# A change to a kernel

A Trainium2 kernel in raw Bass. Each change is traced through the code before it is run; then its result is given, and at the end why.

## The inputs

From the reference program:

~~~python
D_MODEL = 1024
BATCH = 1
SEQ = 512
DEPTH = 4
DEC_BATCH = 8
DEC_SEQ = 8
PAST_LEN = 1024
PAGE_SIZE = 128
N_MIXERS = 3
N_A_LAYERS = (DEPTH + 2) // 3
N_B_LAYERS = (DEPTH + 1) // 3
N_C_LAYERS = DEPTH // 3
A_HEAD = 64
A_HEADS = D_MODEL // A_HEAD
A_DECAY_LORA = 64
A_ICLR_LORA = 64
A_GATE_LORA = 128
A_GN_EPS = 64e-5
A_N_MIX = 6
B_HEAD = 64
B_HEADS = D_MODEL // B_HEAD
Q_BLOCK = 128
C_WIDTH = 3
D_FF = 2816
FFN_WIDTH = 3
RMS_EPS = 1e-6
POOL_NUM = 5
POOL_DEN = 4
kernel_name = "hybrid_rwkv7_fox_shortconv_convffn_step"
~~~

The reference program's inputs, by name, type and shape:

~~~text
x_prompt: float32 [1, 512, 1024]
x_sample: float32 [8, 8, 1024]
state_wkv: float32 [2, 8, 16, 64, 64]
state_shift: float32 [2, 8, 1024]
cache_k: float32 [1, 80, 128, 16, 64]
cache_v: float32 [1, 80, 128, 16, 64]
cache_logf: float32 [1, 80, 128, 16]
state_conv_mix: float32 [1, 8, 2, 1024]
state_conv_ffn: float32 [4, 8, 2, 2816]
page_table: int32 [8, 8]
norm_mix_g: float32 [4, 1024]
norm_ffn_g: float32 [4, 1024]
a_mu: float32 [2, 6, 1024]
a_w_rkv: float32 [2, 3, 1024, 1024]
a_w0: float32 [2, 1024]
a_w1: float32 [2, 1024, 64]
a_w2: float32 [2, 64, 1024]
a_a0: float32 [2, 1024]
a_a1: float32 [2, 1024, 64]
a_a2: float32 [2, 64, 1024]
a_g1: float32 [2, 1024, 128]
a_g2: float32 [2, 128, 1024]
a_k_k: float32 [2, 1024]
a_k_a: float32 [2, 1024]
a_r_k: float32 [2, 16, 64]
a_lnx_g: float32 [2, 1024]
a_lnx_b: float32 [2, 1024]
a_w_out: float32 [2, 1024, 1024]
b_w_in: float32 [1, 1024, 4112]
b_f_bias: float32 [1, 16]
b_q_norm_g: float32 [1, 64]
b_k_norm_g: float32 [1, 64]
b_w_out: float32 [1, 1024, 1024]
c_w_in: float32 [1, 1024, 3072]
c_conv_w: float32 [1, 3, 1024]
c_w_out: float32 [1, 1024, 1024]
f_w_up: float32 [4, 1024, 5632]
f_conv_w: float32 [4, 3, 2816]
f_conv_b: float32 [4, 2816]
f_w_down: float32 [4, 2816, 1024]
~~~

## The kernel

This version passes the check below. Parts that the changes do not touch are left out, as marked.

~~~python
from contextlib import ExitStack
import numpy as np
import concourse.bass as bass
from concourse import mybir
F32 = mybir.dt.float32
F32R = mybir.dt.float32r
I32 = mybir.dt.int32
ALU = mybir.AluOpType
ACT = mybir.ActivationFunctionType
AX = mybir.AxisListType
P = 128
D = 1024
KD = D // P
TP = 512
NS, TS = 8, 8
TSN = NS * TS
T = TP + TSN
# ... lines 18 to 33 left out
        self.at = at
    def take(self, n):
        at = self.at
# ... lines 37 to 39 left out
    cols, at = {}, 0
# ... lines 41 to 54 left out
    where, at = {}, 0
# ... lines 56 to 71 left out
    where, at = {}, 0
# ... lines 73 to 78 left out
def build_program(nc, I, O, mixers=MIXERS):
# ... lines 80 to 82 left out
    with ctx:
        m = Map((nc.sbuf_base + 31) // 32 * 32)
        def at(name, shape, dt, offset):
            return nc.alloc_sbuf_tensor_at(name, [P] + list(shape), dt, offset=offset)
        def sb(name, shape, dt=F32):
            return at(name, shape, dt, m.take(4 * int(np.prod(shape))))
        def sem(name):
            return ctx.enter_context(nc.semaphore(name))
        x = sb("x", [KD, T])
        xh_at = m.at
        xh, xl = sb("xh", [KD, T], F32R), sb("xl", [KD, T], F32R)
        raw = sb("raw", [RAWS, CH, P])
        wh, wl = sb("wh", [SPL, CH, P], F32R), sb("wl", [SPL, CH, P], F32R)
        con = sb("con", [NCON])
        ones, ident, heads = (con[:, CONS[k][0]:CONS[k][0] + P] for k in ("ones", "ident", "heads"))
        par = sb("par", [NPAR])
        qg8 = sb("qg8", [1])
        gneps = sb("gneps", [1])
        eps, warm, free = sb("eps", [1]), sb("warm", [1]), sb("free", [32])
        big = m.at
        f = Map(big)
        at_hh, at_hl = f.take(4 * KF * T), f.take(4 * KF * T)
        hh, hl = at("hh", [KF, T], F32R, at_hh), at("hl", [KF, T], F32R, at_hl)
        misc = f.at
        gate = at("gate", [2, GW], F32, f.take(8 * GW))
        conv = at("conv", [2, GW], F32, f.take(8 * GW))
        hf = at("hf", [T], F32, f.take(4 * T))
        sq = at("sq", [2, T], F32, f.take(8 * T))
        at_rstd = f.take(4 * T)
        rstd = at("rstd", [T], F32, at_rstd)
        co = at("co", [KF, 2 + 2 * NS], F32, f.take(4 * KF * (2 + 2 * NS)))
        cs = at("cs", [KF, 2 * NS], F32, f.take(4 * KF * 2 * NS))
        rs2 = at("rs2", [T], F32, f.take(4 * T))
        assert f.at <= nc.sbuf_usable_end, (f.at, nc.sbuf_usable_end)
        b = Map(big)
        qk = at("qk", [2 * KD, T], F32, b.take(8 * KD * T))
        vg = at("vg", [2 * KD, T], F32, b.take(8 * KD * T))
        lf = at("lf", [T], F32, b.take(4 * T))
        nlf = at("nlf", [TP], F32, b.take(4 * TP))
        fq = at("fq", [4, 16], F32, b.take(4 * 64))
# ... lines 123 to 128 stand in the diff
        sc = at("sc", [2, 2, TP], F32, b.take(16 * TP))
        pt = at("pt", [2, 4, P], F32, b.take(8 * TP))
        vts = at("vts", [2, 4, P], F32, b.take(8 * TP))
        at_pm = b.take(4 * (8 * P + TSN))
        pm, lfp = at("pm", [8 * P + TSN], F32, at_pm), at("lfp", [8, NS, 16], F32, at_pm)
        pts = at("pts", [9, P], F32, b.take(36 * P))
        qz = at("qz", [KD, 32], F32, b.take(128 * KD))
        om = at("om", [4, 64], F32, b.take(1024))
        nfn = at("nfn", [16, TS], F32, b.take(4 * P))
        zn = at("zn", [16, TS], F32, b.take(512))
        fn, hsel = at("fn", [16], F32, b.take(64)), at("hsel", [16], F32, b.take(64))
        fqn = at("fqn", [NS], F32, b.take(32))
        assert b.at <= nc.sbuf_usable_end, (b.at, nc.sbuf_usable_end)
        kv_ = Map(xh_at)
        vp = at("vp", [KR, D], F32, kv_.take(4 * KR * D))
        ft = at("ft", [8 * P], F32, kv_.take(32 * P))
        vtn = at("vtn", [D], F32, kv_.take(4 * D))
        sel = at("sel", [16, TS], F32, kv_.take(4 * P))
        assert kv_.at <= xh_at + 8 * KD * T
        def flat3(t):
            return t[:].rearrange("p a b -> p (a b)")
        a = Map(big)
        rkv = at("rkv", [3 * KD, T], F32, a.take(12 * KD * T))
        at_xn, at_dx = a.take(4 * KD * T), a.take(4 * KD * T)
        xn, dx = at("xn", [KD, T], F32, at_xn), at("dx", [KD, T], F32, at_dx)
        la = at("la", [T], F32, at_rstd)
        sg = at("sg", [T], F32, a.take(4 * T))
        sho = at("sho", [KD, 1 + NS], F32, a.take(4 * KD * (1 + NS)))
        shi = at("shi", [KD, NS], F32, a.take(4 * KD * NS))
        wkvo = at("wkvo", [KD, 64], F32, a.take(2048))
        w2s = at("w2s", [P], F32, a.take(512))
        scan0 = at("scan0", [TP], F32, a.take(4 * TP))
        knt, gvt = at("knt", [80], F32, a.take(320)), at("gvt", [80], F32, a.take(320))
        half16 = at("half16", [2 * KD], F32, a.take(64))
        xta, xtb = at("xta", [5, T], F32, misc), at("xtb", [3, T], F32, at_rstd + 4 * T)
        omu = at("omu", [KD], F32, a.take(4 * KD))
        olo, ohi = at("olo", [KD, T], F32R, big), at("ohi", [KD, T], F32R, big + 4 * KD * T)
# ... lines 166 to 196 left out
        ps = ctx.enter_context(nc.psum_tensor("ps", [P, 8 * 512], F32))
# ... lines 198 to 209 left out
        s_sq, s_squ = sem("s_sq"), sem("s_squ")
# ... lines 211 to 216 left out
        (b_hsq, b_hsm, b_hrt, b_hrc, b_hn, b_f, b_ft, b_fe, b_nl, b_pr, b_ms, b_pg, b_lfp, b_out, b_vtp, b_vts,
         b_s, b_c, b_mx, b_ex, b_rc, b_nm, b_tp, b_pt, b_pv, b_og, b_pre, b_ff, b_zn, b_qb, b_sl, b_ks, b_vu, b_nc, b_nx,
         b_nb, b_sex, b_src, b_ptp, b_pts, b_vs, b_pn, b_stp, b_ogs, b_oxh, b_oxl) = (
            sem("b_" + k) for k in (
                "hsq hsm hrt hrc hn f ft fe nl pr ms pg lfp out vtp vts s c mx ex rc nm tp pt pv og pre ff zn qb sl ks "
                "vu nc nx nb sex src ptp pts vs pn stp ogs oxh oxl").split())
# ... lines 223 to 232 left out
        plan, c, n = {}, 0, 0
# ... lines 234 to 236 left out
        for layer, (kind, idx) in enumerate(mixers):
# ... lines 238 to 247 left out
            for name, nch, ntile in names:
# ... lines 249 to 256 left out
                plan[layer, name] = ph
                c, n = c + nch, n + ntile
        NCHUNK = c
        n_norm, row0, raw_norm, in_place = {}, {}, {}, {}
        q = r0 = 0
        for layer, (kind, _) in enumerate(mixers):
# ... lines 263 to 273 left out
            if kind == "b":
                in_place[layer] = len(in_place)
# ... lines 276 to 279 left out
        def norm_behind(layer, name):
            nxt = (layer, "ffn") if name == "out" else (layer + 1, "mix")
            if nxt not in raw_norm:
                return None
            return PC["gm" if nxt[1] == "mix" else "gf", nxt[0]], raw_norm[nxt]
        def turns(n):
            return n // 2 + 1
        row_end = {idx: plan[layer, "v"].c0 + KD for layer, (kind, idx) in enumerate(mixers) if kind == "a"}
# ... lines 288 to 307 left out
        def split_hi(act, c, i=0, step=0):
# ... lines 309 to 313 left out
            act.activation(wh[:, c % SPL], raw[:, c % RAWS], ACT.Copy).then_inc(s_hi, 1)
        def split_lo(dve, c, i=0, step=0):
# ... lines 316 to 318 left out
            dve.tensor_tensor(wl[:, c % SPL], raw[:, c % RAWS], wh[:, c % SPL].bitcast(F32),
                              ALU.subtract).then_inc(s_lo, 1)
# ... lines 321 to 344 left out
        def norm_act(act, q, to):
            act.activation(warm[:], eps[:], ACT.Sqrt)
            act.wait_ge(s_squ, KD + q * (2 + KD))
            act.activation(to[:], pst(STAT), ACT.Sqrt, bias=eps[:], scale=1.0 / D).then_inc(s_rs, 1)
        def raw_hi(act, g, k, i=0):
# ... lines 350 to 352 left out
            act.activation(xh[:, bass.ds(i * 4 + k, 1)], x[:, bass.ds(i * 4 + k, 1)], ACT.Copy,
                           scale=par[:, bass.ds(i * 4 + gain + k, 1)]).then_inc(s_gh, 1)
        def raw_lo(dve, g, k, i=0):
# ... lines 356 to 359 left out
            dve.scalar_tensor_tensor(xl[:, bass.ds(i * 4 + k, 1)], x[:, bass.ds(i * 4 + k, 1)],
                                     par[:, bass.ds(i * 4 + gain + k, 1)],
                                     xh[:, bass.ds(i * 4 + k, 1)].bitcast(F32), ALU.mult, ALU.subtract)\
# ... lines 363 to 383 left out
        def no_squares(act, ph):
            act.wait_ge(s_squ, squ0(ph.res))
            act.activation(sq[:, 1], con[:, 0:T], ACT.Copy, scale=0.0).then_inc(s_sq, 1)
        def res_act(act, ph, per, g=None, place=None, lead=None, opened=False):
            r = ph.res
            if not opened:
                no_squares(act, ph)
            for i in rounds(act, 2, ph, place is not None or lead is not None):
                for j in range(4):
                    if lead is not None and i * 4 + j == 0:
                        lead()
                    for e in range(per - 1):
                        split_hi(act, ph.c0 + per * j + e + 2, i, 4 * per)
                    if place is not None and i * 4 + j == KD - 1:
                        for k in range(KD - 1):
                            act.wait_ge(s_gu, place * (KD - 1) + k + 1)
                            raw_hi(act, g, k)
                    n = ph.n0 + j
                    act.wait_ge(s_ev[n % 2], i * 2 + turns(n) + 1)
                    act.wait_ge(s_squ, i * 4 + squ0(r) + j + 1)
                    act.activation(sq[:, j % 2:j % 2 + 1], x[:, bass.ds(i * 4 + j, 1)], ACT.Square)\
                        .then_inc(s_sq, 1)
                    if g is not None and (place is None or i * 4 + j == KD - 1):
                        raw_hi(act, g, j, i)
                    split_hi(act, ph.c0 + per * j + per + 1, i, 4 * per)
# ... lines 409 to 426 left out
        def res_pe(pe, ph, per, rh, rl, ready, row_ready=None, g=None, place=None, lead=None, before_sums=None, part_ready=None):
            r = ph.res
            parts = down_chunks() if per > 1 else [(0, CH)]
            if lead is None:
                add_squares(pe, 1, sq0(r) + 1, start=True)
            if ready:
                pe.wait_ge(*ready)
            for i in rounds(pe, 2, ph, place is not None or lead is not None):
                for j in range(4):
                    opens = lead is not None and i * 4 + j == 0
                    used = s_gu if place is not None and i * 4 + j == KD - 1 else None
                    for e, (k0, nk) in enumerate(parts):
                        if part_ready is not None and j == 0:
                            pe.wait_ge(part_ready[0], part_ready[1] + k0 + nk)
                        chunk_mm(pe, ph.c0 + per * j + e, ph.n0 + j, rh, rl, k0, nk, e == 0, e == per - 1,
                                 i, 4 * per, 4, row_ready if j == 0 else None, used, lead if opens else None)
                    if opens:
                        before_sums()
                        add_squares(pe, 1, sq0(r) + 1, start=True)
                    pe.wait_ge(s_sq, i * 4 + sq0(r) + 1 + j)
                    for a in range(2):
                        mm = pe.matmul(pst(STAT, a * HT, (a + 1) * HT), ones,
                                       sq[:, (j + 1) % 2, a * HT:(a + 1) * HT], start=False, stop=False)
                    mm.then_inc(s_squ, 1)
            if g is None:
                last_squares(pe, r)
        def first_chunk(pe, c, n, q, e):
# ... lines 454 to 456 left out
            chunk_mm(pe, c, n, xh, xl, row_ready=(s_gl, KD * e + 1), between=between)
# ... lines 458 to 465 left out
        def up_act(act, layer):
            ph = plan[layer, "up"]
            fb, fw, up = PC["fb", layer], PC["fw", layer], conv0[layer, "up"]
            with act.Fori(0, KF // 2) as i:
                for u in range(2):
# ... lines 471 to 480 left out
                    act.activation(hh[:, bass.ds(i * 2 + u, 1)], one(hf[:]), ACT.Copy).then_inc(s_hh, 1)
        def up_dve(dve, layer):
            ph = plan[layer, "up"]
            fw, up = PC["fw", layer], conv0[layer, "up"]
            with dve.Fori(0, KF // 2) as i:
                for u in range(2):
# ... lines 487 to 510 left out
                    dve.tensor_tensor(hl[:, bass.ds(i * 2 + u, 1)], one(hf[:]),
                                      hh[:, bass.ds(i * 2 + u, 1)].bitcast(F32),
                                      ALU.subtract).then_inc(s_hl, 1)
        def conv_pool(pool, layer, name, e):
            ph, r0, load = plan[layer, name], conv0[layer, name], hist_of[layer, name]
# ... lines 516 to 534 left out
        def convmix_act(act, layer):
            ph, fw, r0 = plan[layer, "in"], PC["cw", 0], conv0[layer, "in"]
            with act.Fori(0, 2) as i:
                for j in range(4):
# ... lines 539 to 542 left out
                    act.activation(conv[:, u, 2:GW], gate[:, u, 0:GW - 2], ACT.Copy,
# ... lines 544 to 546 left out
                    act.activation(hh[:, bass.ds(i * 4 + j, 1)], one(hf[:]), ACT.Copy).then_inc(s_hh, 1)
        def convmix_dve(dve, layer):
            ph, fw, r0 = plan[layer, "in"], PC["cw", 0], conv0[layer, "in"]
            with dve.Fori(0, 2) as i:
                for j in range(4):
# ... lines 552 to 582 left out
                    dve.tensor_tensor(hl[:, bass.ds(i * 4 + j, 1)], one(hf[:]),
                                      hh[:, bass.ds(i * 4 + j, 1)].bitcast(F32), ALU.subtract).then_inc(s_hl, 1)
        def rows_pe(pe, ph, q, e, per):
            for c in range(per):
                if c == 0:
                    first_chunk(pe, ph.c0, ph.n0, q, e)
                else:
                    chunk_mm(pe, ph.c0 + c, ph.n0 + c, xh, xl)
            with pe.Fori(0, ph.nch // per - 1) as i:
                for c in range(per, 2 * per):
                    chunk_mm(pe, ph.c0 + c, ph.n0 + c, xh, xl, i=i, cstep=per, nstep=per)
        def bank(n, w=512):
# ... lines 595 to 598 left out
        def a_norm_act(act, layer, j):
            q = n_norm[layer, "mix"]
            act.activation(warm[:], eps[:], ACT.Sqrt)
            act.wait_ge(s_squ, KD + q * (2 + KD))
            act.activation(rstd[:], pst(STAT), ACT.Sqrt, bias=eps[:], scale=1.0 / D).then_inc(s_rs, 1)
# ... lines 604 to 620 left out
        def differences(dve, j):
            for k in range(KD):
                dve.wait_ge(a_xn, KD * j + k + 1)
                dve.tensor_tensor(dx[:, k, 1:T], xn[:, k, 0:T - 1], xn[:, k, 1:T], ALU.subtract).then_inc(a_dx, 1)
# ... lines 625 to 627 left out
            dve.tensor_tensor(dx[:, :, TP:T].rearrange("p k (s t) -> p k s t", t=TS)[:, :, :, 0], shi[:],
                              starts[:, :, :, 0], ALU.subtract).then_inc(a_dx, 1)
# ... lines 630 to 656 left out
        def low_row(dve, layer, n, k):
            dve.wait_ge(s_xh, row0[layer, "mix"] + n * KD + k + 1)
            dve.tensor_tensor(xl[:, k], mixed(n, k), xh[:, k].bitcast(F32), ALU.subtract).then_inc(s_xl, 1)
# ... lines 660 to 673 left out
        def mix_rows_act(act, layer, j, n):
            r0 = row0[layer, "mix"] + n * KD
            for k in range(KD if n == 0 else 0):
                act.wait_ge(a_xn, KD * j + k + 1)
                act.activation(mixed(0, k), xn[:, k], ACT.Copy, scale=omu[:, k:k + 1]).then_inc(a_om, 1)
            for k in range(KD):
# ... lines 680 to 682 left out
                elif n:
                    before = plan[layer, MIX[n - 1][0]]
                    act.wait_ge(s_mm, before.c0 + before.nch)
                act.activation(xh[:, k], mixed(n, k), ACT.Copy).then_inc(s_xh, 1)
        def mixes(eng, layer, j, mix_rows, chunk, prep_piece, rows_too=None):
            mix_rows(eng, layer, j, 0)
            for n, (name, _) in enumerate(MIX):
                ph = plan[layer, name]
# ... lines 691 to 710 left out
        def mix_chunk_act(act, j, ph, n, name, k):
# ... lines 712 to 718 left out
            elif name == "a1":
                op = act.activation(la[64:P], pst(m_ % 2)[64:P], ACT.Copy)
            else:
# ... lines 722 to 726 left out
                op = act.activation(rkv[:, "rkv".index(name) * KD + k], pst(m_ % 2), ACT.Copy)
# ... lines 728 to 742 left out
        def mix_pe(pe, layer, j, n):
            name = MIX[n][0]
            ph = plan[layer, name]
            r0 = row0[layer, "mix"] + n * KD
            for k in range(ph.nch):
                chunk_mm(pe, ph.c0 + k, ph.n0 + k, xh, xl, row_ready=(s_xl, r0 + 1) if k == 0 else None,
# ... lines 749 to 766 left out
            def at(self, first):
                return slice(first + self.c, first + self.c + 1)
# ... lines 769 to 838 left out
        def row_hi(act, j, n):
            act.wait_ge(a_ga, NF * j + n + 1)
            act.activation(ohi[:, n, 0:TP], rkv[:, n, 0:TP], ACT.Copy).then_inc(a_gh, 1)
        def row_lo(dve, j, n):
            dve.wait_ge(a_gh, NF * j + n + 1)
            dve.tensor_tensor(olo[:, n, 0:TP], rkv[:, n, 0:TP], ohi[:, n, 0:TP].bitcast(F32), ALU.subtract)\
# ... lines 845 to 996 left out
        def gn_sums(act, G):
            act.wait_ge(a_gq, G.cnt(1, 1))
            if G.prompt:
                b_, v_ = (t.rearrange("p (b h) -> p b h", h=16)[:, :, 2 * G.c:2 * G.c + 2]
                          for t in (bank(G.gb, 64), gvt[:, 0:64]))
                act.activation(v_, b_, ACT.Copy).then_inc(a_ge, 1)
            else:
                act.activation(gvt[0:TSN, 64:80], bank(G.gb)[0:TSN, 64:80], ACT.Copy).then_inc(a_ge, 1)
        def prep_act(act, B, G, k):
# ... lines 1006 to 1029 left out
            if k == 8:
                after(act, a_bk, B.cnt(2, 0))
                act.wait_ge(a_cs, B.cnt(1, 1))
                act.activation(pinv[:, 0], csum[:, 0], ACT.Exp, scale=DECAY).then_inc(a_ex, 1)
                act.wait_ge(a_cm, B.cnt(1, 1))
                act.activation(pprev[:, 0], pprev[:, 0], ACT.Exp, scale=-DECAY).then_inc(a_ex, 1)
            if k == 18:
                after(act, a_s, B.tile(NCK, 1 - NCK))
                act.activation(slots[B.s]["p"][:], csum[:, 0], ACT.Exp, scale=-DECAY).then_inc(a_ex, 1)
        def prep_pool(pool, B, G, k):
# ... lines 1040 to 1046 left out
            if k == 5:
                after(pool, a_ar, B.cnt(2, 0))
                after(pool, a_cs, B.cnt(1, 1))
                pool.tensor_tensor(pprev[:, 0], csum[:, 0], zz0, ALU.subtract).then_inc(a_cm, 1)
# ... lines 1051 to 1189 left out
        def inv_act(act, B, k, part):
            sl, inv, of = slots[B.s], steps_of(B.prompt), slice(4 * part, 4 * part + 4)
            for name in rounds_of(B.prompt)[k]:
                _, _, bk, how, _, to, _ = inv[name]
                if how == "copy":
# ... lines 1195 to 1197 left out
                    act.activation(sl[to][:, of], half_of(bk, part), ACT.Copy).then_inc(a_e, 1)
# ... lines 1199 to 1268 left out
        def chain_act(act, B, g, part):
            sl, n = slots[B.s], B.tile(NCK, g + 1)
            if part == 0:
                act.wait_ge(a_cx, n)
                act.activation(xb[:], bank(6, CT), ACT.Copy).then_inc(a_xe, 1)
            if part == 1:
                act.wait_ge(a_cu, n)
                act.activation(ust[:], bank(6)[:, 2 * CT:3 * CT], ACT.Copy).then_inc(a_ue, 1)
            if part == 2:
                act.wait_ge(a_cs2, n)
                to = sst[:, (g + 1) % 2:(g + 1) % 2 + 1] if g < NCK - 1 else wkvo[:, B.at(0)]
                act.activation(to, bank(6)[:, CT:2 * CT].unsqueeze(1), ACT.Copy, scale=sl["p"][:, g, CT - 1:CT])\
                    .then_inc(a_s, 1)
                if g == NCK - 1:
                    act.wait_ge(a_co, n)
                    act.activation(B.row(rkv, 0), bank(4).rearrange("p (c t) -> p c t", t=CT), ACT.Copy)\
# ... lines 1285 to 1400 left out
        def seq_dve(dve, j, B):
# ... lines 1402 to 1426 left out
            dve.tensor_tensor(olo[:, :, TP:T], rows_[0], ohi[:, :, TP:T].bitcast(F32), ALU.subtract).then_inc(a_gl, 1)
            add_states(6)
            add_states(7)
        def seq_act(act, j, B):
            last = Bat(j, KD - 1, 7)
            act.wait_ge(a_qx, 2 * j + 1)
            act.activation(xtq[:, 0, 0:4], pair_cols(0, 0), ACT.Copy).then_inc(a_qxt, 1)
# ... lines 1434 to 1436 left out
            act.activation(xtq[:, 0, 4:8], pair_cols(1, 0), ACT.Copy).then_inc(a_qxt, 1)
# ... lines 1438 to 1441 left out
            act.activation(flat(usq[:, 0]), bank(3), ACT.Copy).then_inc(a_qus, 1)
            act.wait_ge(a_qo, j + 1)
            for n in range(2):
                oe = act.activation(rkv[:, 4 * n:4 * n + 4, TP:T], pair_cols(n, 1), ACT.Copy)
# ... lines 1446 to 1452 left out
            act.activation(ohi[:, :, TP:T], rkv[:, 0:KD, TP:T], ACT.Copy).then_inc(a_gh, 1)
# ... lines 1454 to 1470 left out
        def a_pe(pe, layer, j):
            for n in range(len(MIX)):
                mix_pe(pe, layer, j, n)
            for n in range(2):
                last = plan[layer, MIX[-1][0]].n0 + KD - 1 - n
# ... lines 1476 to 1482 left out
            res_pe(pe, plan[layer, "out"], 1, ohi, olo, None, None, norm_behind(layer, "out"), None,
                   lead, before_sums)
        def a_act(act, layer, j):
# ... lines 1486 to 1501 left out
            res_act(act, plan[layer, "out"], 1, norm_behind(layer, "out"), None, states_out)
            act.wait_ge(a_out, 64 * (j + 1))
        def a_dve(dve, layer, j):
# ... lines 1505 to 1510 left out
            res_dve(dve, plan[layer, "out"], 1, norm_behind(layer, "out"), None, True)
        def a_pool(pool, layer, j):
            pool.wait_ge(s_mm, plan[layer, MIX[-1][0]].c0 + 1)
# ... lines 1514 to 1518 left out
        def proj_act(act, layer):
            ph = plan[layer, "qkvg"]
            for u in range(NQ):
# ... lines 1522 to 1524 left out
                act.activation(qn[:, u % 2], qk[:, u], ACT.Square).then_inc(b_hsq, 1)
# ... lines 1526 to 1529 left out
                act.activation(rn[:, u % 2], pst(3), ACT.Sqrt, bias=eps[:], scale=1.0 / 64).then_inc(b_hrt, 1)
                if u >= KD:
                    act.wait_ge(s_ev[(n + 1) % 2], turns(n + 1) + 1)
                    act.activation(vg[:, u], vg[:, u], ACT.Sigmoid)
        def proj_dve(dve, layer):
            ph = plan[layer, "qkvg"]
            def head_norm(u):
                g = qg8[:] if u < KD else par[:, PC["kg", 0]:PC["kg", 0] + 1]
                dve.wait_ge(b_hrt, u + 1)
                dve.reciprocal(rn[:, u % 2], rn[:, u % 2]).then_inc(b_hrc, 1)
                dve.wait_ge(b_hrc, u + 1)
                dve.scalar_tensor_tensor(qk[:, u], qk[:, u], g, rn[:, u % 2], ALU.mult, ALU.mult).then_inc(b_hn, 1)
            for u in range(NQ):
                c, n = ph.c0 + 2 * u, ph.n0 + 2 * u
                dve.wait_ge(s_mm, c + 1)
                dve.tensor_tensor(qk[:, u], pst(n % 2), rstdb[:], ALU.mult).then_inc(s_ev[n % 2], 1)
                split_lo(dve, c + 2)
                if u:
                    head_norm(u - 1)
                dve.wait_ge(s_mm, c + 2)
                dve.tensor_tensor(vg[:, u], pst((n + 1) % 2), rstdb[:], ALU.mult).then_inc(s_ev[(n + 1) % 2], 1)
                split_lo(dve, c + 3)
            head_norm(NQ - 1)
        def proj_pe(pe, layer):
            ph = plan[layer, "qkvg"]
            for u in range(NQ):
                c, n = ph.c0 + 2 * u, ph.n0 + 2 * u
                if u == 0:
                    first_chunk(pe, c, n, n_norm[layer, "mix"], raw_norm[layer, "mix"])
                else:
                    chunk_mm(pe, c, n, xh, xl)
                chunk_mm(pe, c + 1, n + 1, xh, xl)
                pe.wait_ge(b_hsq, u + 1)
                if u:
                    pe.wait_ge(b_hrt, u)
                for a in range(2):
                    mm = pe.matmul(pst(3, a * HT, (a + 1) * HT), heads, qn[:, u % 2, a * HT:(a + 1) * HT],
                                   start=True, stop=True)
                mm.then_inc(b_hsm, 1)
        def forget_act(act, layer):
# ... lines 1570 to 1575 stand in the diff
            act.wait_ge(b_f, 1)
            act.activation(t, lf[0:16], ACT.Abs).then_inc(b_f, 1)
            act.wait_ge(b_f, 2)
            act.activation(t, t, ACT.Exp, scale=-1.0).then_inc(b_f, 1)
            act.wait_ge(b_f, 3)
            act.activation(t, t, ACT.Ln, bias=1.0).then_inc(b_f, 1)
            act.wait_ge(b_ft, 5)
            act.activation(fq[:].rearrange("p a b -> p (a b)"), bank(4, 64), ACT.Copy, scale=-1.0).then_inc(b_fe, 1)
            act.wait_ge(b_ft, 6)
            act.activation(nlf[64:80], bank(7)[64:80], ACT.Copy).then_inc(b_nl, 1)
        def forget_dve(dve, layer):
            ph = plan[layer, "f"]
            dve.wait_ge(s_mm, ph.c0 + 1)
            dve.tensor_tensor(lf[0:16], pst(ph.n0 % 2)[0:16], rstdb[0:16], ALU.mult).then_inc(s_ev[ph.n0 % 2], 1)
            split_lo(dve, ph.c0 + 2)
            dve.memset(nlf[:], 0.0)
            dve.memset(rn[0:16, 0], 1.0).then_inc(b_pr, 1)
            dve.wait_ge(b_f, 4)
            dve.scalar_tensor_tensor(lf[0:16], lf[0:16], 0.0, qn[0:16, 0], ALU.min, ALU.subtract).then_inc(b_pr, 1)
            dve.wait_ge(b_pr, 2)
            dve.tensor_tensor_scan(nlf[0:16], rn[0:16, 0, 0:TP], lf[0:16, 0:TP], 0.0, ALU.mult, ALU.subtract)\
                .then_inc(b_pr, 1)
            dve.wait_ge(b_ft, 5)
            dve.tensor_copy(col[0:TSN, 32:48], bank(3)[0:TSN, 0:16]).then_inc(b_fe, 1)
        def forget_pe(pe, layer):
            ph = plan[layer, "f"]
            chunk_mm(pe, ph.c0, ph.n0, xh, xl)
            pe.wait_ge(b_pr, 3)
            for n in range(4):
                pe.transpose(bank(4)[:, 16 * n:16 * n + 16], nlf[0:16, n * P:(n + 1) * P],
                             ident[0:16, 0:16]).then_inc(b_ft, 1)
            pe.transpose(bank(3)[0:TSN, 0:16], lf[0:16, TP:T], ident[0:16, 0:16]).then_inc(b_ft, 1)
            pe.matmul(bank(7)[64:80], ident[0:16, 0:16], nlf[0:16], start=True, stop=True).then_inc(b_ft, 1)
        NU = 4 * KD
        ORDER = [0, 1, 2, 3]
        def unit_of(U):
            return U // 4, ORDER[U % 4]
        def ccol(k):
# ... lines 1614 to 1637 left out
        def load_keys(sp, s, g):
            load_pair(sp, s, g, kp, I["cache_k"].rearrange("g p k r -> g p (k r)"), b_kd, b_ks)
        def load_values(sp, s, g):
            load_pair(sp, s, g, vp, I["cache_v"], b_vd, b_vu)
        def fox_sp(sp, layer, done):
            first, last = plan[layer, "qkvg"].c0 + 2 * KD, plan[layer, "out"].c0 + SPL + RAWS
            weights_in(sp, done, first + RAWS)
            sp.wait_ge(s_mm, plan[layer, "qkvg"].c0 + 1)
# ... lines 1646 to 1657 left out
            sp.wait_ge(s_mm, plan[layer, "f"].c0 + 1)
# ... lines 1659 to 1666 left out
        def prompt_scores(pe, U):
# ... lines 1668 to 1673 left out
            for h, r in enumerate(half):
                pe.matmul(bank(h, nk), qk[r, i, n * P:nk], qk[r, KD + i, 0:nk], start=True, stop=False)
# ... lines 1676 to 1696 left out
        def prompt_values(pe, U):
            i, n = unit_of(U)
            pe.wait_ge(b_pt, 2 * U + 4)
            if U % 4 == 0:
                pe.wait_ge(b_og, i + 1)
# ... lines 1702 to 1707 left out
        def sample_keys(pe, s, g):
# ... lines 1709 to 1726 left out
            mm.then_inc(b_ks, 1)
        def sample_new_keys(pe, s):
            pe.wait_ge(b_pts, 3 * s + 3)
            for b_ in range(2):
                for a_ in range(4):
                    n = 2 * a_ + b_
                    pe.matmul(bank(7, TSN)[quad(a_)], qz[:, n], qk[:, KD + n, TP:T], start=(b_ == 0), stop=False,
# ... lines 1734 to 1737 left out
            mm.then_inc(b_nc, 1)
# ... lines 1739 to 1749 left out
        def sample_values(pe, s, g):
# ... lines 1751 to 1754 left out
            if g == 0:
                pe.wait_ge(b_ogs, s + 1)
# ... lines 1757 to 1776 left out
        def fox_pe(pe):
# ... lines 1778 to 1797 left out
            for i in range(NS + 1):
# ... lines 1799 to 1804 left out
                    if u == 2:
                        if i < NS:
                            sample_keys(pe, i, 1)
                        if s >= 0:
                            sample_turn(pe, s, 2)
                    if u == 3:
                        if i < NS:
                            sample_keys(pe, i, 2)
                        if s >= 0:
                            sample_values(pe, s, 2)
                def b_piece(u):
                    if u == 0 and s >= 0:
                        sample_turn(pe, s, 0)
                    if u == 1 and s >= 0:
                        sample_turn(pe, s, 1)
                        sample_values(pe, s, 0)
                    if u == 2 and s >= 0:
                        sample_values(pe, s, 1)
                    if u == 3:
                        if s >= 0:
                            sample_values(pe, s, 3)
                            sample_new_values(pe, s)
                        if i < NS:
                            sample_keys(pe, i, 3)
                            sample_new_keys(pe, i)
                for u in range(4):
                    U = 4 * i + u
                    if U + 1 < NU:
                        prompt_scores(pe, U + 1)
                    if U < NU:
                        prompt_turn(pe, U, 0)
                    a_piece(u)
                    if U < NU:
                        prompt_turn(pe, U, 1)
                    b_piece(u)
                    if U < NU:
                        prompt_values(pe, U)
# ... lines 1842 to 1848 stand in the diff
            def values(i):
                act.wait_ge(b_vtp, i + 1)
                act.activation(vts_of(i).rearrange("p a b -> p (a b)"), bank(2), ACT.Copy).then_inc(b_vts, 1)
            def exp(U, h):
                _, n = unit_of(U)
                nk = (n + 1) * P
                act.wait_ge(b_mx, U + 1)
                if U >= 2:
                    act.wait_ge(b_tp, 2 * U - 2)
                act.activation(sc[:, U % 2, h, 0:nk], bank(h, nk), ACT.Exp, bias=ucol(U, 2)[:, h:h + 1],
                               accum_out=ucol(U, 3)[:, h:h + 1]).then_inc(b_ex, 1)
            def turn(U, h):
                _, n = unit_of(U)
                act.wait_ge(b_tp, 2 * U + h + 1)
                act.activation(pt[:, h, 0:n + 1].rearrange("p a b -> p (a b)"), bank(2, (n + 1) * P), ACT.Copy)\
                    .then_inc(b_pt, 1)
            def sample_exp(s):
                act.wait_ge(b_nb, s + 1)
                act.activation(pm[:], ps[:, 2560:2560 + 8 * P + TSN], ACT.Exp, bias=col[:, 49:50],
                               accum_out=col[:, 50:51]).then_inc(b_sex, 1)
            def sample_turn_act(s, r):
                act.wait_ge(b_ptp, 3 * s + r + 1)
                if r < 2:
                    op = act.activation(pts[:, 4 * r:4 * r + 4].rearrange("p a b -> p (a b)"), bank(7), ACT.Copy)
                else:
                    op = act.activation(pts[0:TSN, 8], bank(7, P)[0:TSN], ACT.Copy)
                op.then_inc(b_pts, 1)
            values(0)
            exp(0, 0)
            exp(0, 1)
            act.wait_ge(b_pre, 4)
            act.activation(vtn[0:TSN], ps[0:TSN, 2560:2560 + D], ACT.Copy).then_inc(b_f, 1)
            for i in range(NS + 1):
# ... lines 1882 to 1905 stand in the diff
                dve.memset(ones512, 1.0).then_inc(b_ff, 1)
                dve.wait_ge(b_ff, 1)
                dve.wait_ge(b_pre, 1)
                dve.tensor_tensor_scan(ft[:, 0:512], ones512, bank(5), 0.0, ALU.mult, ALU.subtract).then_inc(b_ff, 1)
                dve.wait_ge(b_ff, 2)
                dve.wait_ge(b_pre, 2)
                dve.tensor_tensor_scan(ft[:, 512:1024], ones512, bank(6), ft[:, 511:512], ALU.mult, ALU.subtract)\
                    .then_inc(b_ff, 1)
                dve.wait_ge(b_ff, 3)
                dve.tensor_scalar(hsel[:], ccol("h16"), ft[:, 1023:1024], -1.0, ALU.mult, ALU.mult).then_inc(b_ff, 1)
            def sample_newest():
                dve.wait_ge(b_pre, 3)
                dve.tensor_copy(fn[0:TSN], bank(4)[0:TSN, 128:144]).then_inc(b_zn, 1)
                dve.wait_ge(b_zn, 1)
                dve.tensor_tensor(zn[0:TSN], fn[0:TSN].unsqueeze(2).to_broadcast([TSN, 16, TS]),
                                  ccol("qm")[0:TSN].unsqueeze(1).to_broadcast([TSN, 16, TS]), ALU.mult)\
                    .then_inc(b_zn, 1)
                dve.wait_ge(b_pre, 5)
                dve.tensor_copy(fqn[:], bank(4)[:, 160:168]).then_inc(b_zn, 1)
            def maxima(U):
                i, n = unit_of(U)
                f = fq[:, n, 2 * i:2 * i + 2]
                dve.wait_ge(b_s, U + 1)
                dve.tensor_reduce(ucol(U, 0), raw_scores((n + 1) * P), AX.X, ALU.max, negate=True).then_inc(b_c, 1)
                dve.wait_ge(b_c, 2 * U + 1)
                dve.tensor_tensor(ucol(U, 1), ucol(U, 0), f, ALU.subtract).then_inc(b_c, 1)
                dve.wait_ge(b_c, 2 * U + 2)
                dve.tensor_tensor(ucol(U, 2), ucol(U, 1), f, ALU.add).then_inc(b_mx, 1)
            def normal(U):
                _, n = unit_of(U)
                nk = (n + 1) * P
                dve.wait_ge(b_ex, 2 * U + 4)
                dve.reciprocal(ucol(U, 3), ucol(U, 3)).then_inc(b_rc, 1)
                dve.wait_ge(b_rc, U + 1)
                for h in range(2):
                    row = sc[:, U % 2, h, 0:nk]
                    dve.tensor_scalar(row, row, ucol(U, 3)[:, h:h + 1], None, ALU.mult).then_inc(b_nm, 1)
            def gate_prompt(i):
                dve.wait_ge(b_pv, 4 * i + 4)
                dve.tensor_tensor(qk[:, i, 0:TP], bank(3), vg[:, KD + i, 0:TP], ALU.mult).then_inc(b_og, 1)
            def queries(s):
                if s:
                    dve.wait_ge(b_nc, s)
                dve.wait_ge(b_ms, 4)
                for h in range(2):
                    r = slice(64 * h, 64 * h + 64)
                    for b_ in range(2):
                        at_ = 16 * b_ + 8 * h
                        op = dve.tensor_copy(qz[r].rearrange("p (a b) c -> p a b c", b=2)[:, :, b_, at_:at_ + TS],
                                             qk[r, 0:KD, TP + s * TS:TP + (s + 1) * TS]
                                             .rearrange("p (a b) q -> p a b q", b=2)[:, :, b_])
                c0 = CONS["negn"][0] + s * TS
                dve.tensor_tensor(nfn[0:TSN], con[0:TSN, c0:c0 + TS].unsqueeze(1).to_broadcast([TSN, 16, TS]),
                                  fn[0:TSN].unsqueeze(2).to_broadcast([TSN, 16, TS]), ALU.subtract).then_inc(b_qb, 1)
            def sample_max(s):
                dve.wait_ge(b_nc, s + 1)
                dve.wait_ge(b_ks, 4 * s + 4)
# ... lines 1963 to 1965 left out
                dve.tensor_tensor(col[:, 52:53], col[:, 48:49], fqn[:, s:s + 1], ALU.subtract).then_inc(b_nx, 1)
# ... lines 1967 to 1970 left out
                dve.reciprocal(col[:, 51:52], col[:, 50:51]).then_inc(b_src, 1)
            def sample_normal(s):
                dve.wait_ge(b_vs, s + 1)
                dve.wait_ge(b_src, s + 1)
                if s:
                    dve.wait_ge(b_stp, s)
                dve.scalar_tensor_tensor(om[:], bank(4, 256).rearrange("p (j c) -> p j c", c=64), col[:, 51:52],
                                         ccol("hq4").unsqueeze(2).to_broadcast([P, 4, 64]),
                                         ALU.mult, ALU.mult).then_inc(b_pn, 1)
            def sample_gate(s):
                dve.wait_ge(b_stp, s + 1)
                tok_ = slice(TP + s * TS, TP + (s + 1) * TS)
                dve.tensor_tensor(qk[:, 0:KD, tok_], bank(4)[:, 256:320].rearrange("p (n q) -> p n q", q=TS),
                                  vg[:, KD:, tok_], ALU.mult).then_inc(b_ogs, 1)
            sample_forget()
            maxima(0)
            sample_newest()
            normal(0)
            for i in range(NS + 1):
                s = i - 1
                for u in range(4):
                    U = 4 * i + u
                    if u == 0:
                        if s >= 1:
                            sample_normal(s - 1)
                        if s >= 0:
                            sample_max(s)
                    if U + 1 < NU:
                        maxima(U + 1)
                    if u == 0:
                        if s >= 0 and s < KD:
                            gate_prompt(s)
                        if i < NS:
                            queries(i)
                        if s >= 0:
                            sample_sum(s)
                    if U + 1 < NU:
# ... lines 2008 to 2018 stand in the diff
            pool.wait_ge(b_ms, 1)
            pool.memset(pts[64:P, 8], 0.0).then_inc(b_ms, 1)
            pool.wait_ge(b_ms, 2)
            pool.memset(nfn[64:P], 0.0).then_inc(b_ms, 1)
            pool.wait_ge(b_ms, 3)
            pool.memset(qz[:], 0.0).then_inc(b_ms, 1)
            pool.wait_ge(b_ms, 4)
            for s in range(NS):
                if s:
                    pool.wait_ge(b_ks, 4 * s)
                    pool.wait_ge(b_sl, s)
                pool.tensor_copy(sel[:], ident[:, 16 * s:16 * s + 16].unsqueeze(2).to_broadcast([P, 16, TS]))\
                    .then_inc(b_sl, 1)
        @block.sync
        def _(sp):
            done = 0
            for layer, (kind, idx) in enumerate(mixers):
                if kind == "b":
                    done = fox_sp(sp, layer, done)
            weights_in(sp, done, NCHUNK)
        @block.tensor
        def _(pe):
            pe.wait_ge(s_const, 16 * NCONST)
            for k in range(KD):
                add_squares(pe, k % 2, k + 1, start=(k == 0), stop=(k == KD - 1))
            for layer, (kind, idx) in enumerate(mixers):
                if kind == "a":
                    a_pe(pe, layer, idx)
                if kind == "b":
# ... lines 2048 to 2054 stand in the diff
                    res_pe(pe, plan[layer, "out"], 1, hh, hl, None, (s_hl, conv0[layer, "in"] + 1),
                           norm_behind(layer, "out"))
                rows_pe(pe, plan[layer, "up"], n_norm[layer, "ffn"], raw_norm[layer, "ffn"], 4)
                res_pe(pe, plan[layer, "down"], len(down_chunks()), hh, hl, None,
                       g=norm_behind(layer, "down"), part_ready=(s_hl, conv0[layer, "up"]))
        def history_in(act, layer, name, src):
            if conv0[layer, name]:
                act.wait_ge(s_pad, conv0[layer, name])
            act.dma_start(cs[:, 0:src.shape[1]], src).then_inc(s_cs, 16)
        def history_out(act, layer, name, dst):
            act.wait_ge(s_cap, conv0[layer, name] + dst.shape[1])
            act.dma_start(dst, co[:, 0:dst.shape[1]]).then_inc(s_co, 16)
        @block.scalar
        def _(act):
            act.dma_start(con[:], I["consts"]).then_inc(s_const, 16)
            act.dma_start(par[:], I["params"]).then_inc(s_const, 16)
            act.dma_start(x[:], I["x"]).then_inc(s_const, 16)
            act.wait_ge(s_const, 16 * NCONST)
            split_hi(act, 0)
            split_hi(act, 1)
            for k in range(KD):
                square(act, k, k - 1)
            act.wait_ge(s_ev[0], 1)
            act.wait_ge(s_const, 16 * NCONST)
            for layer, (kind, idx) in enumerate(mixers):
                if kind in "ab" and hist_done(layer):
                    act.wait_ge(s_co, 16 * hist_done(layer))
                if kind == "a":
                    a_act(act, layer, idx)
                if kind == "b":
# ... lines 2085 to 2092 stand in the diff
                    convmix_act(act, layer)
                    history_out(act, layer, "in", O["conv_mix"])
                    res_act(act, plan[layer, "out"], 1, norm_behind(layer, "out"))
                history_in(act, layer, "up", I["conv_ffn"][layer])
                norm_act(act, n_norm[layer, "ffn"], rstd)
                no_squares(act, plan[layer, "down"])
                up_act(act, layer)
                history_out(act, layer, "up", O["conv_ffn"][layer])
                res_act(act, plan[layer, "down"], len(down_chunks()), norm_behind(layer, "down"), opened=True)
            last = plan[depth - 1, "down"]
            for n in range(last.n0 + KD - 2, last.n0 + KD):
                act.wait_ge(s_ev[n % 2], turns(n) + 1)
            act.dma_start(O["x"], x[:]).then_inc(s_out, 16)
            act.wait_ge(s_out, 16)
            act.wait_ge(s_co, 16 * len(hist_of))
            if ("b", 0) in mixers:
                act.wait_ge(b_out, 48)
        @block.vector
        def _(dve):
            dve.memset(gneps[:], GN_EPS)
            dve.memset(eps[:], RMS_EPS)
            for b in range(2):
                dve.memset(free[:, 2 * b:2 * b + 1], 0.0).then_inc(s_ev[b], 1)
                dve.memset(free[:, 2 * b + 1:2 * b + 2], 0.0).then_inc(s_cv, 1)
            for n, (s, by) in enumerate(((b_ex, 2), (b_pt, 2), (b_og, 1), (b_pts, 3), (b_sex, 1),
                                         (b_ogs, 1), (b_pn, 1), (a_oe, 1), (a_s, 1))):
                dve.memset(free[:, 4 + n:5 + n], 0.0).then_inc(s, by)
            dve.wait_ge(s_const, 16 * NCONST)
            dve.tensor_scalar(qg8[:], par[:, PC["qg", 0]:PC["qg", 0] + 1], 64.0 ** -0.5, None, ALU.mult)
            split_lo(dve, 0)
            split_lo(dve, 1)
            for layer, (kind, idx) in enumerate(mixers):
                if kind == "a":
                    a_dve(dve, layer, idx)
                if kind == "b":
                    norm_dve(dve, n_norm[layer, "mix"], rstdb)
                    proj_dve(dve, layer)
                    forget_dve(dve, layer)
                    fox_dve(dve)
                    res_dve(dve, plan[layer, "out"], 1, norm_behind(layer, "out"), in_place[layer])
                if kind == "c":
# ... lines 2134 to 2137 left out
                    res_dve(dve, plan[layer, "out"], 1, norm_behind(layer, "out"))
                norm_dve(dve, n_norm[layer, "ffn"], rstd)
                up_dve(dve, layer)
                res_dve(dve, plan[layer, "down"], len(down_chunks()), norm_behind(layer, "down"))
# ... lines 2142 to 2163 left out
    at = 0
# ... lines 2165 to 2169 left out
    for layer, (kind, j) in enumerate(MIXERS):
# ... lines 2171 to 2201 left out
    for layer in range(DEPTH):
# ... lines 2203 to 2250 left out
        at, w = CONS[name]
# ... lines 2252 to 2264 left out
        at, w = MASKS[name]
# ... lines 2266 to 2303 left out
~~~

## The check

Each version is built for the chip and then run in the instruction-level simulator with its race detector on. The run must end, and the outputs must be finite and agree with the reference within bounds. A version can fail by a data race, a semaphore race, a deadlock, NaN or inf, wrong values, a read of memory that it has not written, or a refusal by the build. The simulator fills memory that was never written with NaN and refuses most reads of bytes that still belong to an earlier tile.

## Change 1, to the kernel above

~~~diff
--- before.py
+++ after.py
@@ -123,6 +123,7 @@
         col = at("col", [64], F32, b.take(256))
         pgs = at("pgs", [64], I32, b.take(256))
         KR = 6
+        oxh, oxl = at("oxh", [KD, T], F32R, b.at), at("oxl", [KD, T], F32R, big + 4 * KD * T)
         kp = at("kp", [KR, D], F32, b.take(4 * KR * D))
         qn, rn = at("qn", [2, T], F32, b.at), at("rn", [2, T], F32, b.at + 8 * T)
         rstdb = at("rstdb", [T], F32, b.at + 16 * T)
@@ -1570,6 +1571,7 @@
             ph = plan[layer, "f"]
             split_hi(act, ph.c0 + 2)
             t = qn[0:16, 0]
+            act.activation(warm[:], eps[:], ACT.Exp)
             act.wait_ge(s_ev[ph.n0 % 2], turns(ph.n0) + 1)
             act.activation(lf[0:16], lf[0:16], ACT.Identity,
                            bias=par[0:16, PC["fbias", 0]:PC["fbias", 0] + 1]).then_inc(b_f, 1)
@@ -1842,7 +1844,8 @@
                         if u == 3 and i + 1 < KD:
                             turn_values(pe, i + 1)
             sample_gather(pe, NS - 1)
-        def fox_act(act):
+            pe.wait_ge(b_ogs, NS + 1)
+        def fox_act(act, layer):
             act.dma_start(O["logf"], lf[0:16]).then_inc(b_out, 16)
             act.dma_start(O["k"], qk[:, KD:]).then_inc(b_out, 16)
             act.dma_start(O["v"], vg[:, 0:KD]).then_inc(b_out, 16)
@@ -1882,24 +1885,30 @@
                 s = i - 1
                 for u in range(4):
                     U = 4 * i + u
+                    if u == 0 and s >= 0:
+                        sample_exp(s)
                     if U < NU:
                         turn(U, 0)
-                    if u == 0 and s >= 0:
-                        sample_exp(s)
+                    if U < NU and u == 0:
+                        turn(U, 1)
                     if U + 1 < NU:
                         exp(U + 1, 0)
                         exp(U + 1, 1)
                     if u == 2 and s >= 0:
                         sample_turn_act(s, 2)
-                    if U < NU:
+                    if U < NU and u:
                         turn(U, 1)
                     if u < 2 and s >= 0:
                         sample_turn_act(s, u)
                     if u == 3 and i + 1 < KD:
                         values(i + 1)
+            act.wait_ge(b_og, KD + 1)
+            act.wait_ge(b_ks, 4 * NS)
+            for k in range(KD):
+                act.activation(oxh[:, k, 0:TP], qk[:, k, 0:TP], ACT.Copy).then_inc(b_oxh, 1)
+            no_squares(act, plan[layer, "out"])
             act.wait_ge(b_ogs, NS + 1)
-            for k in range(KD):
-                act.activation(xh[:, k], qk[:, k], ACT.Copy).then_inc(b_oxh, 1)
+            act.activation(oxh[:, :, TP:T], qk[:, 0:KD, TP:T], ACT.Copy).then_inc(b_oxh, 1)
         def fox_dve(dve):
             def sample_forget():
                 ones512 = pts[:, 0:4].rearrange("p a b -> p (a b)")
@@ -2008,11 +2017,17 @@
                         normal(U + 1)
                     if u == 0 and s >= 1:
                         sample_gate(s - 1)
+            dve.wait_ge(b_out, 48)
+            dve.wait_ge(b_nc, NS)
+            for k in range(KD):
+                dve.wait_ge(b_oxh, k + 1)
+                dve.tensor_tensor(oxl[:, k, 0:TP], qk[:, k, 0:TP], oxh[:, k, 0:TP].bitcast(F32), ALU.subtract)\
+                    .then_inc(b_oxl, 1)
             sample_normal(NS - 1)
             sample_gate(NS - 1)
-            for k in range(KD):
-                dve.wait_ge(b_oxh, k + 1)
-                dve.tensor_tensor(xl[:, k], qk[:, k], xh[:, k].bitcast(F32), ALU.subtract).then_inc(b_oxl, 1)
+            dve.wait_ge(b_oxh, KD + 1)
+            dve.tensor_tensor(oxl[:, :, TP:T], qk[:, 0:KD, TP:T], oxh[:, :, TP:T].bitcast(F32), ALU.subtract)\
+                .then_inc(b_oxl, 1)
         def fox_pool(pool, layer):
             pool.wait_ge(s_mm, plan[layer, "f"].c0 + 1)
             pool.memset(vtn[64:P], 0.0).then_inc(b_ms, 1)
@@ -2048,7 +2063,7 @@
                     proj_pe(pe, layer)
                     forget_pe(pe, layer)
                     fox_pe(pe)
-                    res_pe(pe, plan[layer, "out"], 1, xh, xl, None, (b_oxl, 1), norm_behind(layer, "out"),
+                    res_pe(pe, plan[layer, "out"], 1, oxh, oxl, (b_oxl, KD + 1), None, norm_behind(layer, "out"),
                            in_place[layer])
                 if kind == "c":
                     rows_pe(pe, plan[layer, "in"], n_norm[layer, "mix"], raw_norm[layer, "mix"], 12)
@@ -2085,8 +2100,8 @@
                     norm_act(act, n_norm[layer, "mix"], rstdb)
                     proj_act(act, layer)
                     forget_act(act, layer)
-                    fox_act(act)
-                    res_act(act, plan[layer, "out"], 1, norm_behind(layer, "out"), in_place[layer])
+                    fox_act(act, layer)
+                    res_act(act, plan[layer, "out"], 1, norm_behind(layer, "out"), in_place[layer], opened=True)
                 if kind == "c":
                     history_in(act, layer, "in", I["conv_mix"])
                     norm_act(act, n_norm[layer, "mix"], rstd)
~~~

### Trace

1. Hunks in order.
 - Hunk 1: names `oxh` at the offset where `kp` starts and `oxl` at `big + 4 * KD * T`.
 - Hunk 2: adds an Exp of `eps` into `warm` in `forget_act`.
 - Hunk 3: ends `fox_pe` with a wait on `b_ogs`, and gives `fox_act` a `layer` argument.
 - Hunk 4: in Activation's loop, moves `sample_exp(s)` ahead of `turn(U, 0)` and, at u = 0, `turn(U, 1)` ahead of `exp(U+1, ·)`. The tail copies prompt columns to `oxh`, calls `no_squares`, then copies sample columns.
 - Hunk 5: DVE's tail makes `oxl` prompt rows before the last sample's normal and gate, then the sample columns.
 - Hunks 6, 7: `res_pe` reads `oxh, oxl` with ready `(b_oxl, KD + 1)`; `res_act` gets `opened=True`.

2. Addresses, relative to `big`, T = 576. `qk` is [0, 36864), `vg` ends at 73728, `lf` 76032, `nlf` 78080, `fq` 78336, `col` 78592, `pgs` 78848. `kp` is 4·6·1024 = 24576 bytes, [78848, 103424). `oxh` is 4·8·576 = 18432 bytes, [78848, 97280), wholly inside `kp`. `oxl` is [18432, 36864), exactly `qk[:, KD:]`, the keys. No space is added.

3. Is `kp` dead when `oxh` is written? Activation runs `act.wait_ge(b_ks, 4 * NS)`, that is 32. `sample_max` waits `b_ks, 4 * s + 4`, so each sample gives four increments, and 8 samples give 32; `b_ks` is not in the list of preset semaphores. The 32nd is carried by the last PE instruction of `sample_keys(7, 3)`. By the Trainium skill's TensorE page, matmuls start and complete in program order, so earlier readers are finished. The loads preceded those reads. Closed.

4. Are the keys dead when `oxl` is written? There are three readers.
 - The DMA `O["k"]` from `qk[:, KD:]`: DVE waits `b_out, 48`, the full sum of three DMAs at 16 each. The Trainium skill's DMA page warns that only the full count means landed, and 48 is the full total for the printed DMAs.
 - `sample_new_keys` reads `qk[:, KD + n, TP:T]`: DVE waits `b_nc, NS`, one increment per sample, all 8.
 - `prompt_scores(31)` is issued at U = 30, i = 7, u = 2, before `sample_new_keys(7)` at u = 3 on the same in-order PE.

 All three close.

5. Are the sources final? `gate_prompt(i)` writes `qk[:, i, 0:TP]` and increments `b_og`; the preset is 1, so 8 gates give 9 = `KD + 1`, which Activation awaits. `sample_gate` writes only TP:T, disjoint from the early copies. Later `act.wait_ge(b_ogs, NS + 1)`: preset 1 plus 8 gates = 9, so the sample columns are final. `b_oxh` ends at 8 + 1 = 9, matching DVE's `KD + 1`; `b_oxl` ends at 9, matching PE. DVE's wait on `b_oxh` 9 also orders `oxh` before PE.

6. Does the tail deadlock? DVE's prompt rows wait for `b_oxh` 1 to 8. Activation produces those after `b_og` 9 (DVE, i = 8, earlier), `b_ks` 32 (PE, i = 7), and its own i = 8 pieces. Those need `b_nb` 8 from `sample_max(7)` and PE's `sample_turn(7, r)`. PE between them runs `sample_values(7, 0)`, needing `b_ogs` 8, supplied by `sample_gate(6)` inside DVE's loop. None needs `sample_normal(7)`. DVE then runs `sample_normal(7)`, PE `sample_gather(7)`, DVE `sample_gate(7)`, after which PE's and Activation's waits on 9 pass. No cycle.

7. `no_squares` now runs earlier: what lies under `sq[:, 1]`? `misc` is 2·50688 = 101376 (KF = 22). GW's definition is left out; the history shapes suggest 2 + 512 + 8·10 = 594. Then, with each size rounded up to 32 bytes, `sq` begins at 101376 + 4768 + 4768 + 2304 = 113216, and `sq[:, 1]` is [115520, 117824). In the attention map `sc` ends at 111616, `pt` at 115712, `vts` at 119808, then `pm`. So the write hits the tail of `pt` and part of `vts`. Their reader is `prompt_values`; `gate_prompt(7)` waits `b_pv` 32, and Activation holds `b_og` 9. Closed. `pm`, `pts` and `om`, still in use for sample 7, lie higher.

8. With `s_sq` raised early, could PE start the STAT sums while DVE reads bank 4 in `sample_gate(7)`? `res_pe` calls `add_squares` before its `ready` wait. The new `pe.wait_ge(b_ogs, NS + 1)` stands ahead of it and is met only after that gate, DVE's last PSUM read here. Activation's last PSUM reads precede `no_squares`, which raises the awaited `s_sq`. No bank conflict. `squ0` is left out, but its wait was already met before PE entered `res_pe` in the old order. `opened=True` prevents a second increment.

9. Loop order: can `sample_exp(s)` ahead of `turn(4i, 0)` hang? It needs `b_nb` s + 1 from `sample_max(s)`, which waits `b_nc` s + 1 and `b_ks` 4s + 4, both made by PE in trip i - 1, u = 3. `sample_new_keys(i-1)` needs `b_pts` 3(i-1) + 3, filled by Activation's trip i - 1 through u = 2. DVE's earlier `normal(4i)` needs `exp(4i, ·)`, done at u = 3 of trip i - 1. Nothing requires `turn(4i, 0)`.

10. `turn(U, 1)` ahead of `exp(U+1)` at u = 0 needs PE's `prompt_turn(U, 1)`, after `a_piece(0)`. On DVE only `normal(U+1)` and what follows it, `sample_gate(s-1)`, hang on `exp(U+1)`. Does `a_piece(0)` wait on that gate? Its lines are left out. The printed wait on that gate's count is in `sample_values(s, 0)`, in `b_piece(1)`, later. `sample_normal`, `sample_max`, `queries` and `sample_sum` all come before `normal(U+1)` on DVE, and `b_sex` now arrives earlier. At i = 0, u = 0, `queries(0)` likewise precedes `normal(1)`. No cycle in the printed lines.

11. Does moving `sample_exp` overwrite `pm` early? `b_nb` s + 1 follows `sample_new_keys(s)`, which PE issues after `sample_turn(s-1, ·)`. In trip i, PE writes banks 0 and 1 for scores; `sample_exp` reads `ps` columns 2560 up, banks 5 to 7. `pt[:, 1]` is rewritten only after a `b_tp` raised after `prompt_values(U-1)`. Closed.

12. Remaining places. `warm` is a scratch write, and its earlier write in `norm_act` lies behind `s_ev` waits that Activation has since passed; `eps` is set long before. `oxh, oxl` have the shape and dtype of `xh, xl`, and the [P, 8, 64] slices are legal SBUF operands for both engines. `raw_hi` with `place` still waits `s_gu`, raised by the same last-round matmuls. Later `hh` (over `oxl`) and `hl` (over `oxh`) come from the up phase's output, behind this phase on PE.

13. The riskiest access is `oxl` over the keys, closed by `dve.wait_ge(b_out, 48)` with `dve.wait_ge(b_nc, NS)`; next is the early `sq[:, 1]` write, closed by `b_og` 9. The remaining doubt is in left-out lines of `a_piece` and `load_pair`. The forecast is a pass.

Verdict before the run: it passes the check (chance of passing: 86 in 100).

### Result

The version passed the check.

## Why change 1 passed

A near version failed with a data race:

~~~text
PsumBankConflict: PSUM bank conflict (core 0): DVE READ(ps) and the earlier PE WRITE(ps) both use PSUM bank 4, partitions 0-31, and nothing orders them: the earlier instruction is PE instruction #12652 and engine DVE is only synchronized with PE instructions through #12651.
Prior Instruction I-15139 :  PE Matmult wait:S[s_sq]>=27 out=[dt.float32@ps_set+2272:[[4096, 128], [1, 288]]] in=[dt.float32@sq_67_set+576:[[1152, 128], [1, 288]], dt.float32@con_55_set:[[1058, 128], [1, 128]]] start_tensor_calc=True stop_tensor_calc=False tile_size=(128, 128) tile_position=(0, 0) 
[cut]
~~~

From that version to this one:

~~~diff
--- before.py
+++ after.py
@@ -1845,4 +1845,5 @@
                             turn_values(pe, i + 1)
             sample_gather(pe, NS - 1)
+            pe.wait_ge(b_ogs, NS + 1)
         def fox_act(act, layer):
             act.dma_start(O["logf"], lf[0:16]).then_inc(b_out, 16)
~~~

The tightest place is PSUM bank 4 at the end of attention. Activation now calls `no_squares` before it waits `act.wait_ge(b_ogs, NS + 1)`. That raises `s_sq` while DVE may still be gating sample 7. `res_pe` then issues `add_squares(pe, 1, sq0(r) + 1, start=True)` before its `(b_oxl, KD + 1)` wait, so that wait cannot protect the first sums.

The near version lacks only `pe.wait_ge(b_ogs, NS + 1)`. Its message names a PE matmul waiting `s_sq>=27` and reading `sq` at offset 576, which is `sq[:, 1]`. It writes 288 words from `ps` word 2272, that is words 224 to 511 of bank 4. The DVE instruction is not named. It is likely the last `sample_gate`, which reads `bank(4)[:, 256:320]`, inside that range.

With the preset of 1 and eight gates, `b_ogs` reaches 9 only after that read, so PE cannot write first. The rule is in the message and on the Trainium skill's PSUM page: two engines on one bank and quadrant must be ordered.

Before the change `no_squares` ran inside `res_act`, after Activation's own `b_ogs` wait, and that ordered the same sums.

On a chip. No chip run of this version is shown, and a pass in the simulator leaves that open.

The trace in hindsight. The forecast was right. Step 8 decided it: it asked whether PE could start the STAT sums during `sample_gate(7)` and closed on the added wait, the one line the near version lacks. That the first half of STAT lies in bank 4 was not printed in the code; the message's word 2272 confirms it. Step 7 rested on a guessed GW, step 8 on an unprinted `squ0`, and step 10 on left-out lines of `a_piece`. The pass settles, for the simulator, the doubts about `a_piece` and `load_pair`.

To carry over. When a semaphore increment is moved earlier on one engine, find what its waiter does next on another engine. Check that the last PSUM read in that bank is still ordered before the write it releases.
